# A change to a kernel

A Trainium2 kernel in Tile. Each change is traced through the code before it is run; then its result is given, and at the end why.

## The inputs

From the reference program:

~~~python
D_MODEL = 1024
BATCH = 1
SEQ = 1024
DEPTH = 2
CTX_LEN = 256
GRID_W = 64
ROPE_BASE = 10000.0
NORM_EPS = 1e-6
NEG_INF = -1e30
A_HEADS = 8
A_KV_HEADS = 2
A_HEAD_DIM = 64
A_WIDTH = A_HEADS * A_HEAD_DIM
A_KV_WIDTH = A_KV_HEADS * A_HEAD_DIM
WINDOW = 128
A_BLOCK = 128
B_GROUPS = 8
B_WIDTH = D_MODEL // 2
B_GROUP_DIM = B_WIDTH // B_GROUPS
CHUNK = 128
EVEN_MIX = A_WIDTH + B_WIDTH
EVEN_SPLITS = [A_WIDTH, A_WIDTH + A_KV_WIDTH, A_WIDTH + 2 * A_KV_WIDTH,
               A_WIDTH + 2 * A_KV_WIDTH + B_WIDTH, A_WIDTH + 2 * A_KV_WIDTH + 2 * B_WIDTH]
EVEN_IN = A_WIDTH + 2 * A_KV_WIDTH + 2 * B_WIDTH + EVEN_MIX
C_HEADS = 16
C_NOPE = 64
C_ROPE = 32
C_V = 64
Q_RANK = 256
KV_RANK = 128
C_WIDTH = C_HEADS * C_V
ODD_SPLITS = [Q_RANK, Q_RANK + KV_RANK, Q_RANK + KV_RANK + C_ROPE]
ODD_IN = Q_RANK + KV_RANK + C_ROPE + C_WIDTH
Q_BLOCK = 128
N_EVEN = (DEPTH + 1) // 2
N_ODD = DEPTH // 2
kernel_name = 'hybrid_dit_window_gmlp_mla'
_drawn_inputs = setup_inputs
def setup_inputs(seed: int = 0) -> dict:
    key = jax.random.key(seed)
    ks = jax.random.split(key, 24)
    f32 = jnp.float32
    def nrm(k, shape, s=1.0):
        return jax.random.normal(k, shape, f32) * s
    def w(k, shape, fan_in, g=1.0):
        return nrm(k, shape, g * fan_in ** -0.5)
    def gain(k, shape):
        return 1.0 + nrm(k, shape, 0.05)
    return {
        'x': nrm(ks[0], (BATCH, SEQ, D_MODEL)),
        'c': nrm(ks[1], (BATCH, D_MODEL)),
        'ctx': nrm(ks[2], (BATCH, CTX_LEN, D_MODEL)),
        'c_ctx': nrm(ks[3], (D_MODEL,)),
        'norm_g': gain(ks[4], (DEPTH, D_MODEL)),
        'w_ada': w(ks[5], (DEPTH, D_MODEL, 3 * D_MODEL), D_MODEL, 0.5),
        'b_ada': nrm(ks[6], (DEPTH, 3 * D_MODEL), 0.02),
        'w_in0': w(ks[7], (N_EVEN, D_MODEL, EVEN_IN), D_MODEL),
        'sink0': nrm(ks[8], (N_EVEN, A_HEADS), 0.5),
        'gm_ln_g': gain(ks[9], (N_EVEN, B_WIDTH)),
        'gm_ln_b': nrm(ks[10], (N_EVEN, B_WIDTH), 0.02),
        'gm_ws': w(ks[11], (N_EVEN, B_GROUPS, CHUNK, CHUNK), CHUNK),
        'gm_bs': 1.0 + nrm(ks[12], (N_EVEN, B_GROUPS, CHUNK), 0.02),
        'w_out0': w(ks[13], (N_EVEN, EVEN_MIX, D_MODEL), EVEN_MIX),
        'w_in1': w(ks[14], (N_ODD, D_MODEL, ODD_IN), D_MODEL),
        'q_norm': gain(ks[15], (N_ODD, Q_RANK)),
        'w_qb': w(ks[16], (N_ODD, Q_RANK, C_HEADS * (C_NOPE + C_ROPE)), Q_RANK),
        'kv_norm': gain(ks[17], (N_ODD, KV_RANK)),
        'w_kvb': w(ks[18], (N_ODD, KV_RANK, C_HEADS * (C_NOPE + C_V)), KV_RANK),
        'w_out1': w(ks[19], (N_ODD, C_WIDTH, D_MODEL), C_WIDTH),
        'final_g': gain(ks[20], (D_MODEL,)),
    }
def setup_inputs(seed=0):
    import zlib
    import numpy as np
    out = dict(_drawn_inputs(seed))
    spreads = {}
    factors = {'ctx': 6.076,
     'norm_g': 4.853,
     'b_ada': 4.366,
     'sink0': 8.0,
     'gm_ln_g': 8.0,
     'gm_ln_b': 8.0,
     'gm_bs': 8.0,
     'q_norm': 8.0,
     'w_qb': 3.225,
     'kv_norm': 8.0}
    for name, (base, spread) in spreads.items():
        noise = np.random.default_rng([zlib.crc32(name.encode()), seed]).standard_normal(out[name].shape)
        drawn = base * np.exp(spread * noise) if base else spread * noise
        out[name] = __import__('jax').numpy.asarray(drawn.astype(out[name].dtype))
    for name, factor in factors.items():
        out[name] = (out[name] * factor).astype(out[name].dtype)
    return out
~~~

## The kernel

This version passes the check below. Parts that the changes do not touch are left out, as marked.

~~~python
from contextlib import ExitStack
import concourse.bass as bass
import concourse.tile as tile
from concourse import mybir
from concourse.masks import make_identity
F32 = mybir.dt.float32
F32R = mybir.dt.float32r
BF16 = mybir.dt.bfloat16
AF = mybir.ActivationFunctionType
ALU = mybir.AluOpType
AX = mybir.AxisListType
PSUM = bass.MemoryType.PSUM
DRAM = bass.MemoryType.DRAM
P = 128
D = 1024
KC = D // P
TL = 1024
TC = 256
T = TL + TC
NT = T // P
NTL = TL // P
GROUPS = [(0, 512), (512, 512), (1024, 256)]
EPS = 1e-6
NEG = -1e30
PTS = 5
class Kernel:
    def __init__(self, tc, ins, out):
        self.tc = tc
        self.nc = tc.nc
        self.i = ins
        self.out = out
        self.n = 0
        self.loads = []
    def nm(self, s):
        self.n += 1
        return f"{s}_{self.n}"
    def pool(self, es, name, bufs=1, **kw):
        return es.enter_context(self.tc.tile_pool(name=name, bufs=bufs, **kw))
    def t(self, pool, shape, dt, tag, bufs=None):
        kw = {} if bufs is None else {"bufs": bufs}
        return pool.tile(shape, dt, tag=tag, name=self.nm(tag), **kw)
    def wide(self):
        return self.t(self.ps, [P, 1024], F32, "s", bufs=2)
    def bank(self):
        return self.t(self.ps, [P, 512], F32, "b", bufs=self.banks)
    def open_psum(self):
        self.es_ps = ExitStack()
        self.ps = self.pool(self.es_ps, "ps", space=PSUM)
        self.banks = 4
    def hi(self, eng, hi, src):
        nc = self.nc
        if eng == "A":
            nc.scalar.copy(hi, src)
        elif eng == "V":
            nc.vector.tensor_copy(hi, src)
        else:
            nc.gpsimd.tensor_copy(hi, src)
    def lo(self, eng, lo, src, hi):
        e = self.nc.vector if eng == "V" else self.nc.gpsimd
        e.tensor_tensor(lo, src, hi.bitcast(F32), op=ALU.subtract)
    def mm3(self, out, ah, al, bh, bl, start, stop):
        mm = self.nc.tensor.matmul
        mm(out, lhsT=ah, rhs=bh, start=start, stop=False)
        mm(out, lhsT=ah, rhs=bl, start=False, stop=False)
        mm(out, lhsT=al, rhs=bh, start=False, stop=stop)
    def rstd(self, v, n):
        nc = self.nc
        r = self.t(self.small, [P, n], F32, "rs_r", bufs=4)
        w = self.t(self.small, [P, n], F32, "rs_w", bufs=4)
        nc.gpsimd.tensor_tensor(r, v, self.mhalf[:, 0:n], op=ALU.pow)
        nc.vector.tensor_tensor(w, r, r, op=ALU.mult)
        nc.vector.tensor_tensor(w, w, v, op=ALU.mult)
        nc.vector.tensor_scalar(w, w, -0.5, 1.5, op0=ALU.mult, op1=ALU.add)
        nc.vector.tensor_tensor(r, r, w, op=ALU.mult)
        return r
    def rms(self, ss, n, width):
        v = self.t(self.small, [P, n], F32, "rs_v", bufs=4)
        self.nc.vector.tensor_scalar(v, ss, 1.0 / width, EPS, op0=ALU.mult, op1=ALU.add)
        return self.rstd(v, n)
    def load(self, out, src):
        ins = self.nc.sync.dma_start(out, src)
        for prev in self.loads[-2:]:
            self.tc.add_manual_dep(ins.ins, prev.name,
                                   mybir.DependencyInfo(mybir.DependencyClass.NoSync, mybir.DependencyReason.DATA),
                                   reason="load order")
        self.loads.append(ins.ins)
        return ins
    def raw(self, src, shape, load=None):
        r = self.t(self.rawp, [P, D], F32, "raw", bufs=2)
        n = 1
        for s in shape[1:]:
            n *= s
        v = r[:, 0:n]
        if len(shape) == 3:
            v = v.rearrange("p (a b) -> p a b", a=shape[1])
        (load or self.nc.sync.dma_start)(v, src)
        return v
    def wblock(self, pool, src, kc=KC, eng=("A", "G"), load=None):
        raw = self.raw(src, [P, kc, P], load)
        step = min(4, kc)
        out = []
        for k in range(0, kc, step):
            h = self.t(pool, [P, step, P], F32R, "w_hi", bufs=4)
            l = self.t(pool, [P, step, P], F32R, "w_lo", bufs=4)
            self.hi(eng[0], h, raw[:, k:k + step])
            self.lo(eng[1], l, raw[:, k:k + step], h)
            out += [(h[:, j], l[:, j]) for j in range(step)]
        return out
    def project(self, w, xh, xl, g0, gn):
        ps = self.bank()[:, 0:gn]
        for _ in self.project_steps(ps, w, xh, xl, g0, gn, len(w)):
            pass
        return ps
    def project_steps(self, ps, w, xh, xl, g0, gn, step):
        for k, (wh, wl) in enumerate(w):
            self.mm3(ps, wh, wl, xh[:, k, g0:g0 + gn], xl[:, k, g0:g0 + gn], k == 0, k == len(w) - 1)
            if k % step == step - 1 and k < len(w) - 1:
                yield
    def silu2(self, out, ps):
        nc = self.nc
        nc.scalar.activation(out, ps, AF.Tanh, scale=0.5)
        nc.vector.scalar_tensor_tensor(out, out, 1.0, ps, op0=ALU.add, op1=ALU.mult)
    def run(self):
        nc = self.nc
        with ExitStack() as es:
# ... lines 126 to 130 left out
            self.ident = cp.tile([P, P], F32, name="ident")
            make_identity(nc, self.ident)
            self.ones = cp.tile([P, 64], F32, name="ones")
            nc.vector.memset(self.ones, 1.0)
            self.identb = cp.tile([P, P], BF16, name="identb")
            nc.vector.tensor_copy(self.identb, self.ident)
            self.mhalf = cp.tile([P, 16], F32, name="mhalf")
            nc.vector.memset(self.mhalf, -0.5)
            self.m_prev = cp.tile([P, P], BF16, name="m_prev")
            self.m_next = cp.tile([P, P], BF16, name="m_next")
# ... lines 141 to 144 left out
            self.q_d = dr.tile([512, T], F32, name="q_d")
            self.u_d = dr.tile([512, T], F32, name="u_d")
            self.y_d = dr.tile([D, T], F32, name="y_d")
            self.c_d = dr.tile([D, TL], F32, name="c_d")
            self.x1_d = dr.tile([TL, D], F32, name="x1_d")
            self.g1_d = dr.tile([D, TL], F32, name="g1_d")
            self.pe_d = dr.tile([512, TL], F32, name="pe_d")
            self.s_d = dr.tile([8, 2, TL], F32, name="s_d")
            self.r_d = dr.tile([8, 2, TL], F32, name="r_d")
            self.gate_d = dr.tile([4, 2, 512], F32, name="gate_d")
            self.aT = [cp.tile([P, 2, KC], F32, name=f"aT{l}") for l in range(2)]
            self.sT = [cp.tile([P, 2, KC], F32, name=f"sT{l}") for l in range(2)]
# ... lines 157 to 162 left out
    def ada_setup(self, load):
        nc, i, cp = self.nc, self.i, self.cp
        cc = cp.tile([P, KC, 2], F32, name="cc")
        load(cc, i["ccT"])
        self.ng = cp.tile([P, 2, KC], F32, name="ng")
        load(self.ng, i["ngT"])
        self.bt = self.wap.tile([P, 3, 512], F32, name="bt", bufs=1)
        nc.gpsimd.memset(self.bt, 0.0)
        self.cs = cp.tile([P, KC, 32], F32, name="cs")
        nc.vector.memset(self.cs, 0.0)
        th = cp.tile([P, KC, 2], F32, name="cth")
# ... lines 174 to 176 left out
    def ada_step(self, bank, k, ps, load=None):
        nc, i = self.nc, self.i
        for h in range(2):
            wa = self.t(self.wap, [P, D], F32, "wa")
            layer, c0 = (bank, h * D) if bank < 2 else (h, 2 * D)
            (load or nc.sync.dma_start)(wa, i["w_ada"][layer, k * P:(k + 1) * P, c0:c0 + D])
            for g in (2 * h, 2 * h + 1):
                nc.tensor.matmul(ps[32 * g:32 * g + 32, 0:512], lhsT=self.cs[:, k, :],
                                 rhs=wa[:, (g % 2) * 512:(g % 2 + 1) * 512], start=k == 0, stop=k == KC - 1)
    def ada_end(self, bank, ps):
# ... lines 187 to 198 left out
        for r in range(2):
# ... lines 200 to 203 left out
            nc.vector.tensor_copy(v(self.sT[bank][:, r]), w(0))
    def gate_tile(self, pool, layer, r):
        g = self.t(pool, [P, 2, 512], F32, "gate_bc", bufs=1)
        for h in range(2):
            self.nc.sync.dma_start(g[:, h], self.gate_d[2 * layer + h, r].partition_broadcast(P))
        return g
    def layer0_in(self):
# ... lines 211 to 213 left out
        hh = hp.tile([P, KC, T], F32R, name="h0h")
        hl = hp.tile([P, KC, T], F32R, name="h0l")
# ... lines 216 to 220 left out
        self.vt = kp.tile([P, NT, P], F32, name="vt")
        self.kk = [[kp.tile([P, T], F32R, name=f"k{a}{b}") for a in "hl"] for b in range(2)]
# ... lines 223 to 226 left out
        def load(g0, gn):
            xs = []
            for j in range(gn // P):
                x = self.t(xp, [P, D], F32, "x", bufs=5)
                load_(x, i["xs"][g0 + j * P:g0 + (j + 1) * P, :])
                xs.append(x)
            return xs
        def norm(xs):
            n = len(xs)
            ss = self.t(self.small, [P, 4], F32, "ss")
            for j, x in enumerate(xs):
                junk = self.t(xp, [P, D], BF16, "junk", bufs=1)
                nc.scalar.activation(junk, x, AF.Square, accum_out=ss[:, j:j + 1])
            r = self.rms(ss[:, 0:n], n, D)
            for j in range(n):
                nc.vector.tensor_scalar_mul(xs[j], xs[j], r[:, j:j + 1])
        def flip(xs, c, tp):
            for j, x in enumerate(xs):
                nc.tensor.transpose(tp[:, j * P:(j + 1) * P], x[:, c * P:(c + 1) * P], self.ident)
            return tp
        def modulate(g0, gn, c, tp):
            rr = 0 if g0 < TL else 1
            hf = self.t(xp, [P, 512], F32, "hf", bufs=3)
            nc.scalar.activation(hf[:, :gn], tp[:, :gn], AF.Identity,
                                 bias=self.sT[0][:, rr, c:c + 1], scale=self.aT[0][:, rr, c:c + 1])
            self.hi("V", hh[:, c, g0:g0 + gn], hf[:, :gn])
            self.lo("V" if c % 2 else "G", hl[:, c, g0:g0 + gn], hf[:, :gn], hh[:, c, g0:g0 + gn])
# ... lines 254 to 281 left out
        ca = rp.tile([P, TL], F32, name="ca", bufs=1)
        sa = rp.tile([P, TL], F32, name="sa", bufs=1)
# ... lines 284 to 287 left out
        def qk(w, dst, g0, gn):
            ps = self.project(w, hh, hl, g0, gn)
            d = dst[:, g0:g0 + gn]
            nc.scalar.copy(d, ps)
            if g0 < TL:
                sh = self.t(xp, [P, 512], F32, "hf", bufs=3)
                nc.vector.stream_shuffle(sh, d, swap)
                nc.gpsimd.tensor_tensor(d, d, ca[:, g0:g0 + gn], op=ALU.mult)
                nc.vector.tensor_tensor(sh, sh, sa[:, g0:g0 + gn], op=ALU.mult)
                nc.vector.tensor_tensor(d, d, sh, op=ALU.add)
        ada = [(b, k) for b in (1, 2) for k in range(KC)]
        def ada_steps(n):
            for _ in range(n):
                if not ada:
                    return
                b, k = ada.pop(0)
                if k == 0:
                    self.ada_ps = self.bank()
                self.ada_step(b, k, self.ada_ps)
                if k == KC - 1:
                    self.ada_end(b, self.ada_ps)
# ... lines 309 to 338 left out
        sg = bp.tile([P, 4, T], F32, name="sg")
        es_m = ExitStack()
        mp = self.pool(es_m, "mp", bufs=2, side="right")
        vwh = mp.tile([P, KC, 640], F32R, name="vwh", bufs=1)
        vwl = mp.tile([P, KC, 640], F32R, name="vwl", bufs=1)
        wsT = mp.tile([P, 8, P], F32, name="wsT", bufs=1)
        lng = mp.tile([P, 512], F32, name="lng", bufs=1)
        lnb = mp.tile([P, 512], F32, name="lnb", bufs=1)
        bsb = mp.tile([P, 4, P], F32, name="bsb", bufs=1)
        nc.sync.dma_start(wsT, i["wsT"])
        nc.sync.dma_start(lng, i["ln_g"].partition_broadcast(P))
        nc.sync.dma_start(lnb, i["ln_b"].partition_broadcast(P))
        for hf in range(2):
            nc.sync.dma_start(bsb[64 * hf:64 * hf + 64], i["bs"][hf].partition_broadcast(64))
        for j in range(4):
            w = self.wblock(wp, i["w0"][j])
# ... lines 355 to 361 left out
        def spatial(t, z):
            tp = self.bank()
            for g in range(8):
                o = tp[64 * (g % 2):64 * (g % 2) + 64, (g // 2) * P:(g // 2 + 1) * P]
                nc.tensor.matmul(o, lhsT=z[:, g * 64:(g + 1) * 64], rhs=wsT[:, g], start=True, stop=True)
            tv = tp.rearrange("p (a b) -> p a b", a=4)
            nc.vector.tensor_tensor(tv, tv, bsb, op=ALU.add)
            u = sg[:, :, t * P:(t + 1) * P]
            nc.vector.tensor_tensor(u, u, tv, op=ALU.mult)
            nc.sync.dma_start(self.u_d[:, t * P:(t + 1) * P].rearrange("(a p) c -> p a c", p=P), u)
# ... lines 372 to 405 left out
        self.ya = {}
        def gate(j, kind):
            if kind == "a":
                w = wa0 if j == 0 else self.wblock(wp, i["w0"][13 + j])
# ... lines 410 to 414 left out
            for g0, gn in GROUPS:
# ... lines 416 to 428 left out
                yield
        for _ in gate(0, "a"):
            pass
        dense = (x for j, kind in ((0, "b"), (1, "a"), (1, "b"), (2, "a"), (2, "b"), (3, "a"), (3, "b"))
                 for x in gate(j, kind))
        closed = False
        for n, _ in enumerate(self.attention0(ap)):
# ... lines 436 to 442 left out
    def load_wo(self):
        self.es_wo = ExitStack()
        wop = self.pool(self.es_wo, "wo")
        self.woh = wop.tile([P, KC, D], F32R, name="woh")
        self.wol = wop.tile([P, KC, D], F32R, name="wol")
        for k in range(KC):
            raw = self.raw(self.i["w_out0"][k * P:(k + 1) * P, :], [P, D])
            self.hi("A", self.woh[:, k], raw)
            self.lo("G", self.wol[:, k], raw, self.woh[:, k])
    def attention0(self, ap):
        nc, i = self.nc, self.i
        scale = 64 ** -0.5
        nsink = ap.tile([P, 8], F32, name="nsink", bufs=1)
        nc.sync.dma_start(nsink, i["sink"].partition_broadcast(P))
        sink = ap.tile([P, 8], F32, name="sink", bufs=1)
        nc.vector.tensor_copy(sink, nsink)
        nc.vector.tensor_scalar_mul(nsink, nsink, -1.0)
        def queries(hp):
            qf = self.t(ap, [P, T], F32, "qf", bufs=1)
            nc.sync.dma_start(qf, self.q_d[hp * P:(hp + 1) * P, :])
            out = []
            for e in range(2):
                r, o = slice(64 * e, 64 * e + 64), slice(64 - 64 * e, 128 - 64 * e)
                qs = self.t(ap, [P, T], F32R, "qs", bufs=3)
                self.hi("A", qs[r], qf[r])
                self.lo("V", qs[o], qf[r], qs[r])
                out.append(qs)
            return out
# ... lines 471 to 503 left out
        def back(p, tiles):
            n = len(tiles)
            pt = self.t(ap, [P, 5, P], F32, "pt")
            for a in range(0, n, 4):
                m = min(4, n - a)
                tp = self.bank()
                for j in range(m):
                    nc.tensor.transpose(tp[:, j * P:(j + 1) * P], p[:, (a + j) * P:(a + j + 1) * P], self.ident)
                e = nc.scalar.copy if a == 0 else nc.vector.tensor_copy
                e(pt[:, a:a + m], tp[:, 0:m * P].rearrange("p (a b) -> p a b", a=m))
            return pt
        def av(hp, qt, pts, tiles, acc):
            o = (qt % 2) * P
            for j, kt in enumerate(tiles):
                for e in range(2):
                    nc.tensor.matmul(acc[64 * e:64 * e + 64, o:o + P],
                                     lhsT=self.vt[:, kt, (hp // 2) * 64:(hp // 2) * 64 + 64],
                                     rhs=pts[e][:, j], start=j == 0, stop=j == len(tiles) - 1)
            if qt % 2:
                cols = slice((qt - 1) * P, (qt + 1) * P)
                y = self.ya[hp][:, cols]
                nc.vector.scalar_tensor_tensor(y, acc[:, 0:2 * P], 0.5, y, op0=ALU.mult, op1=ALU.mult)
                nc.sync.dma_start(self.y_d[hp * P:(hp + 1) * P, cols], y)
        pend, pts, accs = [], {}, {}
        def finish(u):
            hp, qt, e, p, tiles = u
            pts[e] = back(p, tiles)
            if e == 1:
                if qt % 2 == 0:
                    accs[0] = self.bank()
                av(hp, qt, pts, tiles, accs[0])
# ... lines 535 to 548 left out
    def layer0_out(self):
# ... lines 550 to 553 left out
        def front(t):
            r = 0 if t < NTL else 1
            if r not in gates:
                gates[r] = self.gate_tile(op, 0, r)
            yf = self.t(op, [P, KC, P], F32, "yf")
            nc.sync.dma_start(yf, self.y_d[:, t * P:(t + 1) * P].rearrange("(k p) c -> p k c", p=P))
# ... lines 560 to 597 left out
        for t in range(NT):
            cur = (t, *front(t))
            if t == 0:
# ... lines 601 to 603 left out
                self.h1h = hp.tile([P, KC, T], F32R, name="h1h")
                self.h1l = hp.tile([P, KC, T], F32R, name="h1l")
# ... lines 606 to 611 left out
    def layer1_in(self):
# ... lines 613 to 615 left out
        self.qnh = lp.tile([P, 2, TL], F32R, name="qnh")
        self.qnl = lp.tile([P, 2, TL], F32R, name="qnl")
        self.kvh = lp.tile([P, T], F32R, name="kvh")
        self.kvl = lp.tile([P, T], F32R, name="kvl")
        self.pk = lp.tile([P, T], F32, name="pk")
        qn = lp.tile([P, 2], F32, name="qn")
        kn = lp.tile([P, 1], F32, name="kn")
# ... lines 623 to 625 left out
        cct = rp.tile([P, TL], F32, name="cct", bufs=1)
        sct = rp.tile([P, TL], F32, name="sct", bufs=1)
        def gates(js):
            for j in js:
                w = self.wblock(gp, i["w1g"][j])
                for g0, gn in GROUPS[:2]:
                    ps = self.project(w, self.h1h, self.h1l, g0, gn)
                    gg = self.t(gp, [P, 512], F32, "gg")
                    self.silu2(gg, ps)
                    nc.sync.dma_start(self.g1_d[j * P:(j + 1) * P, g0:g0 + gn], gg)
# ... lines 636 to 638 left out
        wh = ip.tile([P, KC, 416], F32R, name="w1h", bufs=1)
        wl = ip.tile([P, KC, 416], F32R, name="w1l", bufs=1)
# ... lines 641 to 705 left out
                transposes(*prev)
            prev = (g0, gn, toks)
        gates([2])
        transposes(*prev)
        es.close()
        def rope(g):
            w = self.wblock(gp, i["wq_p"][g], kc=2, eng=("V", "G"))
            for g0, gn in GROUPS[:2]:
                ps = self.project(w, self.qnh, self.qnl, g0, gn)
                c = slice(g0, g0 + gn)
                qp = self.t(rp, [P, 512], F32, "qp")
                nc.scalar.copy(qp, ps)
                sh = self.t(rp, [P, 512], F32, "qsh")
                nc.vector.stream_shuffle(sh, qp, swap)
                nc.gpsimd.tensor_tensor(qp, qp, cct[:, c], op=ALU.mult)
                nc.gpsimd.tensor_tensor(sh, sh, sct[:, c], op=ALU.mult)
                nc.gpsimd.tensor_tensor(qp, qp, sh, op=ALU.add)
                nc.sync.dma_start(self.pe_d[g * P:(g + 1) * P, c], qp)
        for j in range(4):
            if j < 2:
                gates([3 + j])
            rope(j)
        es_r.close()
        self.open_attention1()
        gates([5])
        self.prep_first()
        gates(range(6, 8))
        self.es_h1.close()
    def open_attention1(self):
        nc = self.nc
        self.es_c1 = ExitStack()
        k1 = self.pool(self.es_c1, "c1keep")
        self.kring = [[(k1.tile([P, T], F32R, name=f"kh0{e}"), k1.tile([P, T], F32R, name=f"kl0{e}"))
                       for e in range(2)]]
        self.vpool = [k1]
        self.es_c1t = ExitStack()
        self.c1 = self.pool(self.es_c1t, "c1temp", bufs=2)
        self.qpool = [self.c1]
        self.kpe(0)
    def kpe(self, par):
        for kh, kl in self.kring[par]:
            self.hi("A", kh[64:96], self.pk[64:96])
            self.lo("V", kl[64:96], self.pk[64:96], kh[64:96])
    def prep_first(self):
        self.v4, self.wq, self.pq = {}, {}, {}
        for p in (self.prep_v(0), self.prep_pair(0), self.prep_q(0, 0)):
            for _ in p:
                pass
    QG = 256
    def prep_v(self, g):
        nc, i, c1 = self.nc, self.i, self.c1
        yield
        cols = slice(g * 256, (g + 1) * 256)
        raw = self.raw(i["wkv_v"][:, cols], [P, 256])
        wvh = self.t(c1, [P, 256], F32R, "wvh", bufs=1)
        wvl = self.t(c1, [P, 256], F32R, "wvl", bufs=1)
        self.hi("A", wvh, raw)
        self.lo("V", wvl, raw, wvh)
        yield
        for a in range(0, NT, 2):
            tp = self.bank()
            for b in range(2):
                kt = slice((a + b) * P, (a + b + 1) * P)
                self.mm3(tp[:, b * 256:(b + 1) * 256], self.kvh[:, kt], self.kvl[:, kt], wvh, wvl, True, True)
            yield
            if a == 0:
                v4 = self.t(self.vpool[g % 2], [P, NT, 256], F32, "v4", bufs=1)
                self.v4[g] = v4
            nc.scalar.copy(v4[:, a:a + 2], tp.rearrange("p (a b) -> p a b", a=2))
            yield
    def prep_pair(self, hp):
        nc, i, c1 = self.nc, self.i, self.c1
        yield
        w = self.wblock(c1, i["wkv_k"][:, hp * P:(hp + 1) * P].unsqueeze(1), kc=1, eng=("V", "G"))
        self.wq[hp] = self.wblock(c1, i["wq_n"][hp], kc=2, eng=("V", "G"))
        yield
        ring = self.kring[hp % 2]
        kvh, kvl = self.kvh.unsqueeze(1), self.kvl.unsqueeze(1)
        for g0, gn in GROUPS:
            ps = self.project(w, kvh, kvl, g0, gn)
            yield
            c = slice(g0, g0 + gn)
            src = [ps[64 * e:64 * e + 64] for e in range(2)]
            for e in range(2):
                nc.scalar.copy(ring[e][0][0:64, c], src[e])
            for e in range(2):
                nc.vector.tensor_tensor(ring[e][1][0:64, c], src[e], ring[e][0][0:64, c].bitcast(F32), op=ALU.subtract)
            yield
    def prep_q(self, hp, qg):
        nc = self.nc
        pool = self.qpool[qg % len(self.qpool)]
        cols = slice(qg * self.QG, (qg + 1) * self.QG)
        pe = self.t(self.c1, [P, 2, self.QG], F32, "pe", bufs=2)
        nc.sync.dma_start(pe[64:96], self.pe_d[64 * hp:64 * hp + 64, cols].rearrange("(e p) c -> p e c", e=2))
        tp = self.bank()
        w = self.wq[hp]
        for k in range(2):
            self.mm3(tp[:, 0:self.QG], *w[k], self.qnh[:, k, cols], self.qnl[:, k, cols], k == 0, k == 1)
        yield
        qh = self.t(pool, [P, 2, self.QG], F32R, "qh", bufs=1)
        ql = self.t(pool, [P, 2, self.QG], F32R, "ql", bufs=1)
        src = [tp[64 * e:64 * e + 64, 0:self.QG] for e in range(2)]
        for e in range(2):
            nc.scalar.copy(qh[0:64, e], src[e])
        for e in range(2):
            nc.vector.tensor_tensor(ql[0:64, e], src[e], qh[0:64, e].bitcast(F32), op=ALU.subtract)
        self.hi("A", qh[64:96], pe[64:96])
        self.lo("G", ql[64:96], pe[64:96], qh[64:96])
        self.pq[(hp, qg)] = [(qh[:, e], ql[:, e]) for e in range(2)]
        yield
    def layer1_attention(self):
        nc, i = self.nc, self.i
        scale = 96 ** -0.5
        QG = self.QG
        self.es_c2 = ExitStack()
        self.k2 = k2 = self.pool(self.es_c2, "c2keep", side="right")
        self.kring.append([(k2.tile([P, T], F32R, name=f"kh1{e}"), k2.tile([P, T], F32R, name=f"kl1{e}"))
                           for e in range(2)])
        self.vpool.append(k2)
        self.wo1 = {}
        self.o1 = self.pool(self.es_c2, "o1", side="right")
        self.es_c2t = es = ExitStack()
        pp = self.pool(es, "ptp", bufs=PTS, side="right")
        c2 = self.pool(es, "c2temp", bufs=2, side="right")
        self.qpool.append(c2)
        self.kpe(1)
        self.es_ps.close()
        self.es_ps = ExitStack()
        self.ps = self.pool(self.es_ps, "psC", space=PSUM)
        self.banks = 2
        units = [(hp, qg, e) for hp in range(8) for qg in range(TL // QG) for e in range(2)]
        N = len(units)
        cur, pts, accs, folds = {}, {}, {}, {}
        def scores(n, a):
            hp, qg, e = units[n]
            (qh, ql), (kh, kl) = self.pq[(hp, qg)][e], self.kring[hp % 2][e]
            if a == 0:
                pts[n] = self.t(pp, [P, NT, QG], F32, "pt")
            s = self.t(self.ps, [P, 512], F32, "s", bufs=4)
            for b in range(2):
                c = slice((a + b) * P, (a + b + 1) * P)
                self.mm3(s[:, b * QG:(b + 1) * QG], kh[0:96, c], kl[0:96, c], qh[0:96], ql[0:96], True, True)
            nc.scalar.copy(pts[n][:, a:a + 2], s.rearrange("p (a b) -> p a b", a=2))
        def maxima(n, a):
            v = pts[n][:, a:a + 2]
            if a == 2:
                cur[n] = self.t(c2, [P, 2, QG], F32, "mx", bufs=2)
                nc.vector.tensor_tensor(cur[n], v, pts[n][:, 0:2], op=ALU.max)
            else:
                nc.vector.tensor_tensor(cur[n], v, cur[n], op=ALU.max)
            if a == NT - 2:
                nc.vector.tensor_tensor(cur[n][:, 0], cur[n][:, 0], cur[n][:, 1], op=ALU.max)
        def maximum(n):
            mx = cur[n]
            tp = self.t(self.ps, [P, 512], F32, "tm", bufs=1)
            for j in range(2):
                nc.tensor.transpose(tp[:, j * P:(j + 1) * P], mx[:, 0, j * P:(j + 1) * P], self.ident)
            st = self.t(c2, [P, 2], F32, "stC", bufs=2)
            nc.vector.reduce_max(st, tp[:, 0:QG].rearrange("p (a b) -> p a b", a=2), axis=AX.X)
            cur[n] = (tp, st)
        def spread(n):
            tp, st = cur[n]
            for j in range(2):
                nc.tensor.transpose(tp[:, QG + j * P:QG + (j + 1) * P], st[:, j:j + 1].broadcast_to([P, P]), self.ident)
            cur[n] = mb = self.t(c2, [P, QG], F32, "mb", bufs=2)
            nc.scalar.copy(mb, tp[:, QG:2 * QG])
        def shift(n, a):
            mv = cur[n].unsqueeze(1).broadcast_to([P, 2, QG])
            v = pts[n][:, a:a + 2]
            (nc.vector if a in SHIFT_V else nc.gpsimd).tensor_tensor(v, v, mv, op=ALU.subtract)
        def exponent(n, a, b):
            nc.scalar.activation(pts[n][:, a:b], pts[n][:, a:b], AF.Exp, scale=scale)
        def fold(n, eng):
            pt = pts[n]
            if eng == "V":
                folds[n, 0] = g = self.t(c2, [P, 2, QG], F32, "half", bufs=1)
                nc.vector.tensor_tensor(g, pt[:, 0:2], pt[:, 2:4], op=ALU.add)
                return
            folds[n] = f = self.t(c2, [P, 2, QG], F32, "fold", bufs=3)
            nc.gpsimd.tensor_tensor(f, pt[:, 6:8], pt[:, 8:10], op=ALU.add)
            nc.gpsimd.tensor_tensor(f, f, pt[:, 4:6], op=ALU.add)
            nc.gpsimd.tensor_tensor(f, f, folds.pop((n, 0)), op=ALU.add)
        def av(m, k0, k1):
            hp, qg, _ = units[2 * m]
            if k0 == 0:
                accs[m] = self.t(self.ps, [P, 512], F32, "acc", bufs=1)
            for kt in range(k0, k1):
                for e in range(2):
                    vc = ((2 * hp + e) % 4) * 64
                    nc.tensor.matmul(accs[m][64 * e:64 * e + 64, 0:QG], lhsT=self.v4[hp // 2][:, kt, vc:vc + 64],
                                     rhs=pts[2 * m + e][:, kt], start=kt == 0, stop=kt == NT - 1)
        def sums(m):
            for j in range(2):
                for e in range(2):
                    nc.tensor.matmul(accs[m][64 * e:64 * e + 64, QG:2 * QG], lhsT=self.ones, rhs=folds[2 * m + e][:, j],
                                     start=j == 0, stop=j == 1)
        def gated(m):
            hp, qg, _ = units[2 * m]
            acc = accs.pop(m)
            rows, cols = slice(hp * P, (hp + 1) * P), slice(qg * QG, (qg + 1) * QG)
            gt = self.t(c2, [P, QG], F32, "gt", bufs=2)
            nc.sync.dma_start(gt, self.g1_d[rows, cols])
            sm = self.t(c2, [P, QG], F32, "sm", bufs=1)
            nc.scalar.copy(sm, acc[:, QG:2 * QG])
            nc.sync.dma_start(self.s_d[hp, :, cols], sm[0:P:64])
            nc.vector.scalar_tensor_tensor(gt, acc[:, 0:QG], 0.5, gt, op0=ALU.mult, op1=ALU.mult)
            nc.sync.dma_start(self.c_d[rows, cols], gt)
        def invert(hp, c0, c1):
            n = (c1 - c0) // 64
            v = self.t(c2, [P, 16], F32, "rec", bufs=2)[:, 0:n]
            flat = lambda d: d[hp, :, c0:c1].rearrange("e (p c) -> e p c", c=n)
            for e in range(2):
                nc.sync.dma_start(v[64 * e:64 * e + 64], flat(self.s_d)[e])
            yield
            nc.vector.reciprocal(v, v)
            for e in range(2):
                nc.sync.dma_start(flat(self.r_d)[e], v[64 * e:64 * e + 64])
        K, V = (0, 1, 3, 5, 8, 9, 11, 13), (0, 2, 4, 6, 8, 10)
        def plan(n):
            s, hp = n % 16, n // 8
            if s == 0:
                self.values = self.prep_v(hp // 2 + 1) if hp < 6 else iter(())
            if s % 8 == 0 and hp < 7:
                self.pairs = self.prep_pair(hp + 1)
            out = []
            if s % 8 == 6:
                if hp < 7:
                    out.append(self.prep_q(hp + 1, 0))
            elif s % 2 == 0:
                out.append(self.prep_q(hp, s % 8 // 2 + 1))
            if s in K and hp < 7:
                out.append(self.pairs)
            if s in V:
                out.append(self.values)
            return out
        SHIFT_V = (6, 8, 4)
        preps, inv = [], []
        E = mybir.EngineType
        with self.tc.manual_schedule(engines={E.PE, E.Activation, E.DVE, E.Pool}):
            for n in range(N + 5):
                m = (n - 3) // 2
                odd = n % 2
                work = 0 <= m < N // 2
                new, old = n < N, 1 <= n <= N
                if new:
                    scores(n, 0)
                    scores(n, 2)
                if old:
                    maximum(n - 1)
                if new:
                    maxima(n, 2)
                if odd and m > 0:
                    sums(m - 1)
                for p in preps:
                    next(p, None)
                if odd and m > 0:
                    gated(m - 1)
                    for v in inv:
                        next(v, None)
                    if m % 4 == 0 and m < N // 2:
                        inv.append(invert(m // 4 - 1, 0, TL))
                    elif m > 28:
                        inv.append(invert(7, (m - 29) * 256, (m - 28) * 256))
                    next(inv[-1], None) if inv else None
                if new:
                    scores(n, 4)
                    scores(n, 6)
                if old:
                    spread(n - 1)
                    for a in (6, 8, 4, 2, 0):
                        shift(n - 1, a)
                if new:
                    scores(n, 8)
                    for a in (4, 6, 8):
                        maxima(n, a)
                if old:
                    exponent(n - 1, 6, 10)
                    exponent(n - 1, 4, 6)
                    exponent(n - 1, 0, 4)
                if 2 <= n <= N + 1:
                    fold(n - 2, "V")
                    fold(n - 2, "G")
                preps = plan(n) if new else []
                for p in preps:
                    next(p, None)
                if work:
                    av(m, *((0, 5) if odd else (5, NT)))
                if n == N - 3:
                    self.es_c1t.close()
                    self.es_wx = ExitStack()
                    self.wxp = self.pool(self.es_wx, "wx")
                if N - 6 <= n < N + 1:
                    self.load_wo1((0, 1, 2, 5, 6, 3, 4)[n - N + 6])
                if n == N:
                    self.out_load()
                if n == N + 1:
                    self.out_split(pp)
            for v in inv:
                next(v, None)
            self.load_wo1(7)
        self.es_ps.close()
        self.open_psum()
    def load_wo1(self, k):
        ring = [t for r in self.kring for t in r]
        if k in (0, 1):
            h, l = ring[k]
        elif k in (3, 4):
            h, l = ring[k - 1]
        else:
            pool, tag, bufs = {2: (self.vpool[0], "v4", 1), 7: (self.vpool[1], "v4", 1)}.get(k) or (self.wxp, "wx", 2)
            w = self.t(pool, [P, 2, D], F32R, tag, bufs=bufs)
            h, l = w[:, 0], w[:, 1]
        h, l = h[:, 0:D], l[:, 0:D]
        raw = self.raw(self.i["w_out1"][k * P:(k + 1) * P, :], [P, D])
        self.hi("A", h, raw)
        self.lo("G" if k in (0, 1, 2) else "V", l, raw, h)
        self.wo1[k] = (h, l)
    def y_load(self, pool, t):
        nc = self.nc
        yf = self.t(pool, [P, KC, P], F32, "yf")
        nc.sync.dma_start(yf, self.c_d[:, t * P:(t + 1) * P].rearrange("(k p) c -> p k c", p=P))
        rt = self.t(pool, [P, KC, P], F32, "rt", bufs=1)
        for e in range(2):
            nc.sync.dma_start(rt[64 * e:64 * e + 64], self.r_d[:, e, t * P:(t + 1) * P].partition_broadcast(64))
        return yf, rt
    def y_split(self, yf, rt, yh, yl):
        self.nc.vector.tensor_tensor(yf, yf, rt, op=ALU.mult)
        self.hi("A", yh, yf)
        self.lo("V", yl, yf, yh)
    def out_load(self):
        nc = self.nc
        self.y0 = self.y_load(self.o1, 0)
        self.gate1 = self.gate_tile(self.o1, 1, 0)
    def out_split(self, pool):
        w = self.t(pool, [P, 2, KC, P], F32R, "pt")
        self.yhl0 = w[:, 0], w[:, 1]
        self.y_split(*self.y0, *self.yhl0)
    def layer1_out(self):
        nc, i = self.nc, self.i
        ORDER = (0, 1, 2, 5, 6, 3, 4, 7)
        gate = self.gate1
        def project(yh, yl):
            ps = self.wide()
            for h in range(2):
                cols = slice(h * 512, (h + 1) * 512)
                for n, k in enumerate(ORDER):
                    wh, wl = self.wo1[k]
                    self.mm3(ps[:, cols], yh[:, k], yl[:, k], wh[:, cols], wl[:, cols], n == 0, n == KC - 1)
            return ps
        ps = project(*self.yhl0)
        self.es_c2t.close()
        es = ExitStack()
        op = self.pool(es, "out1", bufs=2)
        fg = op.tile([P, D], F32, name="fg", bufs=1)
        nc.sync.dma_start(fg, i["final_g"].partition_broadcast(P))
        for t in range(NTL):
            if t:
                y = self.y_load(op, t)
                yh = self.t(op, [P, KC, P], F32R, "yh")
                yl = self.t(op, [P, KC, P], F32R, "yl")
                self.y_split(*y, yh, yl)
                ps = project(yh, yl)
            x = self.t(op, [P, D], F32, "x", bufs=2)
            nc.sync.dma_start(x, self.x1_d[t * P:(t + 1) * P, :])
            ss = self.t(self.small, [P, 2], F32, "ss1")
            for h in range(2):
                cols = slice(h * 512, (h + 1) * 512)
                nc.vector.tensor_tensor(ps[:, cols], ps[:, cols], gate[:, h], op=ALU.mult)
                nc.vector.tensor_tensor(x[:, cols], x[:, cols], ps[:, cols], op=ALU.add)
                nc.scalar.activation(ps[:, cols], x[:, cols], AF.Square, accum_out=ss[:, h:h + 1])
            nc.vector.tensor_tensor(ss[:, 0:1], ss[:, 0:1], ss[:, 1:2], op=ALU.add)
            r = self.rms(ss[:, 0:1], 1, D)
            o = self.t(op, [P, D], F32, "o", bufs=2)
            nc.vector.scalar_tensor_tensor(o, x, r[:, 0:1], fg, op0=ALU.mult, op1=ALU.mult)
            nc.sync.dma_start(self.out[t * P:(t + 1) * P, :], o)
        es.close()
        self.es_c2.close()
        self.es_wx.close()
        self.es_c1.close()
        self.es_l1.close()
def _layout(inputs):
    import numpy as np
    g = {k: np.asarray(v) for k, v in inputs.items()}
    a = {}
    a["xs"] = np.concatenate([g["x"][0], g["ctx"][0]], axis=0)
    col = lambda v: v.reshape(KC, P).T
    a["ccT"] = np.stack([col(g["c"][0]), col(g["c_ctx"])], axis=-1)
    a["ngT"] = np.stack([col(g["norm_g"][0]), col(g["norm_g"][1])], axis=1)
    b = g["b_ada"].reshape(2, 6, 512)
    banks = [[b[0, j] for j in range(4)], [b[1, j] for j in range(4)], [b[0, 4], b[0, 5], b[1, 4], b[1, 5]]]
    a["bada"] = np.stack([np.stack([np.stack([rows[j] for rows in banks])] * 2) for j in range(4)])
    a["w_ada"] = g["w_ada"]
    w = g["w_in0"][0]
    starts = ([768 + 128 * j for j in range(4)] + [1792 + 512 + 128 * j for j in range(4)] + [512]
              + [128 * j for j in range(4)] + [1792 + 128 * j for j in range(4)])
    blk = lambda m, s, kc: m[:, s:s + P].reshape(kc, P, P).transpose(1, 0, 2)
    a["w0"] = np.stack([blk(w, s, KC) for s in starts])
    a["wv"] = np.concatenate([w[:, 640:768], w[:, 1280:1792]], axis=1).reshape(KC, P, 640)
    a["wsT"] = g["gm_ws"][0].transpose(2, 0, 1)
    a["ln_g"] = g["gm_ln_g"][0]
    a["ln_b"] = g["gm_ln_b"][0]
    a["bs"] = g["gm_bs"][0].reshape(4, 2, P).transpose(1, 0, 2)
    a["sink"] = g["sink0"][0]
    a["w_out0"] = g["w_out0"][0]
    w = g["w_in1"][0]
    a["w1a"] = w[:, 0:416]
    a["w1g"] = np.stack([blk(w, 416 + 128 * j, KC) for j in range(8)])
    a["qnT"] = g["q_norm"][0].reshape(2, P).T
    a["kvnT"] = g["kv_norm"][0].reshape(1, P).T
    w = g["w_qb"][0].reshape(256, 16, 96)
    wn = w[:, :, 0:64].reshape(256, 1024)
    wp = w[:, :, 64:96].reshape(256, 512)
    a["wq_n"] = np.stack([blk(wn, 128 * j, 2) for j in range(8)])
    a["wq_p"] = np.stack([blk(wp, 128 * j, 2) for j in range(4)])
    w = g["w_kvb"][0].reshape(128, 16, 128)
    a["wkv_k"] = w[:, :, 0:64].reshape(128, 1024)
    a["wkv_v"] = w[:, :, 64:128].reshape(128, 1024)
    a["w_out1"] = g["w_out1"][0]
    a["final_g"] = g["final_g"]
    tok = np.arange(TL)
    pos = np.stack([tok // 64, tok % 64]).astype(np.float32)
    for names, hd in ((("ca", "sa"), 64), (("cc", "sc"), 32)):
        half = hd // 4
        dim = np.arange(P) % hd
        inv = (10000.0 ** (-np.arange(half, dtype=np.float32) / np.float32(half))).astype(np.float32)
        ang = pos[dim // (2 * half)] * inv[dim % half][:, None]
        sign = np.where(dim % (2 * half) < half, -1.0, 1.0).astype(np.float32)[:, None]
        a[names[0]] = np.cos(ang).astype(np.float32)
        a[names[1]] = (np.sin(ang) * sign).astype(np.float32)
    return {k: np.ascontiguousarray(v, dtype=np.float32) for k, v in a.items()}
def kernel(**inputs):
    import numpy as np
    import concourse.bacc as bacc
    from concourse.bass_utils import run_bass_kernel_spmd
    nc = bacc.Bacc("TRN2", target_bir_lowering=False, num_devices=1)
    arrays, ins = {}, {}
    for name, a in _layout(inputs).items():
        arrays[f"in_{name}_dram"] = a
        ins[name] = nc.dram_tensor(f"in_{name}_dram", a.shape, mybir.dt.from_np(a.dtype), kind="ExternalInput").ap()
    out = nc.dram_tensor("out_0_dram", (TL, D), F32, kind="ExternalOutput").ap()
    with tile.TileContext(nc, schedule_with_timeline_sim=True) as tc:
        Kernel(tc, ins, out).run()
    r = run_bass_kernel_spmd(nc, [arrays], core_ids=[0])
    return r.results[0]["out_0_dram"].reshape(1, TL, D)
~~~

## The check

Each version is built for the chip and then run in the instruction-level simulator with its race detector on. The run must end, and the outputs must be finite and agree with the reference within bounds. A version can fail by a data race, a semaphore race, a deadlock, NaN or inf, wrong values, a read of memory that it has not written, or a refusal by the build. The simulator fills memory that was never written with NaN and refuses most reads of bytes that still belong to an earlier tile. Tile gives a tile its slot at its first write; tiles of one tag take their slots in the order in which the code first writes them, while other ready work may be reordered; a deadlock over slots is found when the kernel is built.

## Change 1, to the kernel above

~~~diff
--- before.py
+++ after.py
@@ -903,16 +903,16 @@
             hp, qg, _ = units[2 * m]
             acc = accs.pop(m)
             rows, cols = slice(hp * P, (hp + 1) * P), slice(qg * QG, (qg + 1) * QG)
-            gt = self.t(c2, [P, QG], F32, "gt", bufs=2)
+            gt = self.t(k2, [P, QG], F32, "gt", bufs=2)
             nc.sync.dma_start(gt, self.g1_d[rows, cols])
-            sm = self.t(c2, [P, QG], F32, "sm", bufs=1)
+            sm = self.t(k2, [P, QG], F32, "sm", bufs=1)
             nc.scalar.copy(sm, acc[:, QG:2 * QG])
             nc.sync.dma_start(self.s_d[hp, :, cols], sm[0:P:64])
             nc.vector.scalar_tensor_tensor(gt, acc[:, 0:QG], 0.5, gt, op0=ALU.mult, op1=ALU.mult)
             nc.sync.dma_start(self.c_d[rows, cols], gt)
         def invert(hp, c0, c1):
             n = (c1 - c0) // 64
-            v = self.t(c2, [P, 16], F32, "rec", bufs=2)[:, 0:n]
+            v = self.t(k2, [P, 16], F32, "rec", bufs=2)[:, 0:n]
             flat = lambda d: d[hp, :, c0:c1].rearrange("e (p c) -> e p c", c=n)
             for e in range(2):
                 nc.sync.dma_start(v[64 * e:64 * e + 64], flat(self.s_d)[e])
@@ -999,10 +999,10 @@
                 if n == N:
                     self.out_load()
                 if n == N + 1:
-                    self.out_split(pp)
+                    self.out_split()
+            self.load_wo1(7)
             for v in inv:
                 next(v, None)
-            self.load_wo1(7)
         self.es_ps.close()
         self.open_psum()
     def load_wo1(self, k):
@@ -1035,15 +1035,13 @@
     def out_load(self):
         nc = self.nc
         self.y0 = self.y_load(self.o1, 0)
-        self.gate1 = self.gate_tile(self.o1, 1, 0)
-    def out_split(self, pool):
-        w = self.t(pool, [P, 2, KC, P], F32R, "pt")
+    def out_split(self):
+        w = self.t(self.wxp, [P, 2, KC, P], F32R, "y0", bufs=1)
         self.yhl0 = w[:, 0], w[:, 1]
         self.y_split(*self.y0, *self.yhl0)
     def layer1_out(self):
         nc, i = self.nc, self.i
         ORDER = (0, 1, 2, 5, 6, 3, 4, 7)
-        gate = self.gate1
         def project(yh, yl):
             ps = self.wide()
             for h in range(2):
@@ -1056,8 +1054,8 @@
         self.es_c2t.close()
         es = ExitStack()
         op = self.pool(es, "out1", bufs=2)
+        gate = self.gate_tile(op, 1, 0)
         fg = op.tile([P, D], F32, name="fg", bufs=1)
-        nc.sync.dma_start(fg, i["final_g"].partition_broadcast(P))
         for t in range(NTL):
             if t:
                 y = self.y_load(op, t)
@@ -1067,6 +1065,8 @@
                 ps = project(yh, yl)
             x = self.t(op, [P, D], F32, "x", bufs=2)
             nc.sync.dma_start(x, self.x1_d[t * P:(t + 1) * P, :])
+            if t == 0:
+                nc.sync.dma_start(fg, i["final_g"].partition_broadcast(P))
             ss = self.t(self.small, [P, 2], F32, "ss1")
             for h in range(2):
                 cols = slice(h * 512, (h + 1) * 512)
~~~

### Trace

1. Hunks in order.
 - `gated`: tags "gt" (2 × 1 KiB) and "sm" (1 KiB) move from `c2` to `k2`.
 - `invert`: tag "rec" (2 × 64 B) moves to `k2`.
 - Loop end: `out_split()` loses its argument, and `load_wo1(7)` goes ahead of the last `next(v, None)` round.
 - `out_load` no longer makes `gate1`. `out_split` takes an 8 KiB tile "y0" from `wxp` in place of a "pt" slot of `pp`.
 - `layer1_out`: `gate` comes from `gate_tile(op, 1, 0)`, and the `fg` load moves behind the first `x` load.

2. Names and lifetimes in `k2`. `k2` is a local bound by `self.k2 = k2 = self.pool(...)` before both closures run. It belongs to `es_c2`, closed at the end of `layer1_out`, while `c2` belonged to `es_c2t`, closed earlier. The move only lengthens the lives. Does any tag collide? Tags in `k2` are the ring names and "v4", so "gt", "sm" and "rec" are new there. Buffer counts stay 2, 1 and 2.

3. First trips through "rec". At n=11, m=4, `invert(0, 0, 1024)` is appended and its two loads are issued; at n=13 the next round does the reciprocal and the stores. At the end m=29, 30, 31, 32 append quarter inverts for head pair 7. An odd n that opens a generator first advances the older ones, so at most two slots are in play, as the two buffers allow.

4. Does the moved `load_wo1(7)` overwrite values still needed? N = 64. It writes the `k2` "v4" slot, holding group 3 for hp 6 and 7. `av` last runs with m=31: n=65 gives (0,5), n=66 gives (5,10). At n=67 and n=68, m=32 and `work` is false. The load comes after the loop, so both its position and the tile release put it behind those matmuls. Its 8 KiB fits the 10 KiB slot.

5. Can the new order stall under the fixed engine order? ScalarE gets `hi(7)`, which needs the raw DMA and the release of "v4"; VectorE gets `lo(7)`, which needs `hi(7)`. Next VectorE runs the reciprocal of `invert(7, 768, 1024)`, which needs `s_d` stores made from `gated(31)` at n=67. Neither `hi(7)` nor the raw load needs that reciprocal: "raw" has two slots, last used at n=63 and n=64 by finished split work. No cycle forms.

6. Who reads the late `r_d` columns? Columns 768 to 1023 of head pair 7 are read by `y_load(op, t)` for t ≥ 6, written in code after the stores. The t=0 load at n=64 needs columns 0 to 127: `invert(7, 0, 256)` was opened at n=61 and stores at n=63. Both orders stand, with DRAM tiles tracked by Tile.

7. Is `wxp` open when "y0" is taken? It opens at n=61 (`n == N - 3`); `out_split()` runs at n=65. Its bytes may cover `c1temp`. Last users there: qh/ql of (7,2), read by `scores(61, ...)`, issued before the close in that trip; and `pe` of (7,3), read by the second step of `prep_q(7, 3)` at n=61, also before. The reuse waits for releases, all of which lie earlier in every engine's order.

8. "y0" contents. `w[:, 0]` and `w[:, 1]` are each [128, 8, 128], fully written by `hi("A", yh, yf)` and `lo("V", ...)` before `project(*self.yhl0)` reads them. Previously the tile lived in `pp` and had to precede `es_c2t.close()`; now `es_wx.close()` is later still. The tag is separate from "wx", so k=5 and k=6 keep their two slots.

9. Space, since "y0" is new. `c1temp` holds wvh+wvl 2048, w_hi+w_lo 8192, pe 4096, qh+ql 4096: 18432 bytes. `wxp` was 16384 and becomes 24576. `o1` falls from 12288 to 8192. The old maximum of the pair was 18432+12288 = 30720; the new is 24576+8192 = 32768, so the peak rises 2048 bytes. `k2` gains 3200 bytes and `c2` loses the same.

10. Whole sum at n=65 from printed tiles: constants about 3072, raw 8192, l1 tiles about 31808, c1keep 30720, `wxp` 24576, `k2` 33920, `o1` 8192, `ptp` 51200, `c2temp` 14400. That totals 206080, with under 1 KiB more for `small`. The Trainium skill's SBUF page gives about 208 KiB usable. About 6 KiB remains. Some pool openings are in left-out lines, so the margin is not exact, but nothing printed overruns it.

11. In `layer1_out`, `es_c2t` is closed before "out1" opens, freeing 65600 bytes. `op` holds gate 4096, fg 4096, yf 8192, rt 4096, yh 8192, yl 8192, x 8192, o 8192: 53248 bytes. It fits. The closing order op, c2, wx, c1, l1 still unwinds each side's stack.

12. Gate source: `gate_d[2 + h, 0]` is filled by the layer 0 ada work (`ada_end` is partly left out), which the old `out_load` read too. Both halves of `g` are DMA-written before `gate[:, h]` is read by VectorE. Any other reader of `gate1`? None printed.

13. `fg` is now first written inside the t=0 trip, ahead of the `scalar_tensor_tensor` that reads it; later trips find it loaded. It has its own slot, so the delayed first write displaces nothing.

14. Engine legality: the moved tiles keep engines and shapes. `sm` still evacuates PSUM by ScalarE, `gt` reads one PSUM input on VectorE, and DMAs touch only SBUF and DRAM. No PSUM tile changes.

15. Forecast: no suspicion led to a fault. The riskiest new access is the "y0" write over former `c1temp` bytes, closed by the readers at n=61 standing before `self.es_c1t.close()`. The remaining doubt is the 2 KiB rise in peak space against pool openings not printed. A pass is expected.

Verdict before the run: it passes the check (chance of passing: 86 in 100).

### Result

The version passed the check.

## Why change 1 passed

A near version read memory that it had not written, or went out of bounds:

~~~text
RuntimeError: Attempt to read data for sbuf tensor fg_14531 (id: 1518) accessed memory that's potentially conflicting with
  - qsh_1190_7562 (line 41, 
~~~

From that version to this one:

~~~diff
--- before.py
+++ after.py
@@ -1058,6 +1058,4 @@
         fg = op.tile([P, D], F32, name="fg", bufs=1)
         for t in range(NTL):
-            if t == 1:
-                nc.sync.dma_start(fg, i["final_g"].partition_broadcast(P))
             if t:
                 y = self.y_load(op, t)
@@ -1068,4 +1066,6 @@
             x = self.t(op, [P, D], F32, "x", bufs=2)
             nc.sync.dma_start(x, self.x1_d[t * P:(t + 1) * P, :])
+            if t == 0:
+                nc.sync.dma_start(fg, i["final_g"].partition_broadcast(P))
             ss = self.t(self.small, [P, 2], F32, "ss1")
             for h in range(2):
~~~

`fg` is the place most easily broken. `fg = op.tile(...)` gives it no bytes; the rule stated in the check is that a tile takes its slot at its first write. Its only write is now the `final_g` DMA under `if t == 0:`, and its only reader is `nc.vector.scalar_tensor_tensor(o, x, r[:, 0:1], fg, ...)`, which runs in every trip, t=0 included. The DMA stands before that reader in the first trip, so Tile sees write then read and orders them, and trips 1 to 7 reuse the loaded gain.

The near version had the same DMA under `if t == 1:`. There the t=0 trip reads `fg` before any write. The message names `fg_14531` as the tensor read and `qsh_1190_7562` as the conflicting one: `rope`'s "qsh" tile in `layer1_in`, whose bytes `fg` now covers. Only the guard and the position of the load differ, so that run shows what `t == 0` prevents.

The other moves hold as well. "gt", "sm" and "rec" go to `k2`, which outlives `c2`; "y0" is written whole by `y_split` before `project(*self.yhl0)`; `gate` is loaded in `op` before the loop uses it; and `load_wo1(7)` follows the last `av` at n=66. The pass is the simulator's; a chip is not run.

The trace in hindsight. The forecast was right. Step 13 decided it: the first write of `fg` precedes its first read in trip 0. Step 15 ranked "y0" as riskiest, while the near run failed at `fg`.

Step 10 is false at "`c2temp` 14400": it omits qh and ql, which `self.qpool.append(c2)` places there. They add 4096 bytes, giving 18496. The total is 210176, not "206080", so "About 6 KiB remains" should be about 2,700 bytes before `small`. Step 11's "65600" freed is then 51200 + 18496 = 69696; its 53248 for `op` recounts correctly.

The accepted build settles the space doubt. Step 12 rested on `ada_end`, partly left out, and the sum in step 10 partly on pool openings in unseen lines.

To carry over. When a load is moved into a loop behind a trip test, check that the first trip which reads the tile is not earlier than the trip which writes it.
